# A change to a kernel

A Trainium2 kernel in raw Bass. Each change is traced through the code before it is run; then its result is given, and at the end why.

## The inputs

From the reference program:

~~~python
D_MODEL = 1024
BATCH = 1
SEQ = 256
DEPTH = 2
GRID_W = 64
CTX_LEN = 256
N_MIXERS = 4
EPS = 1e-6
ROPE_THETA = 10000.0
Q_BLOCK = 128
FNET_GROUPS = 8
FNET_GROUP_DIM = D_MODEL // FNET_GROUPS
DIFF_HEAD_DIM = 64
DIFF_HEADS = D_MODEL // (2 * DIFF_HEAD_DIM)
HGRN_EXPAND = 128
HGRN_HEADS = D_MODEL // HGRN_EXPAND
HGRN_HEAD_V = D_MODEL // HGRN_HEADS
HGRN_FORGET_DIM = HGRN_HEADS * HGRN_EXPAND
HGRN_CHUNK = 64
GQA_HEAD_DIM = 128
GQA_Q_HEADS = D_MODEL // GQA_HEAD_DIM
GQA_KV_HEADS = 2
GQA_GROUP = GQA_Q_HEADS // GQA_KV_HEADS
D_FF = -(-8 * D_MODEL // (3 * 256)) * 256
N_FNET_LAYERS = len(range(0, DEPTH, N_MIXERS))
N_DIFF_LAYERS = len(range(1, DEPTH, N_MIXERS))
N_HGRN_LAYERS = len(range(2, DEPTH, N_MIXERS))
N_GQA_LAYERS = len(range(3, DEPTH, N_MIXERS))
DEPTH_2 = 1
D_MIX = D_MODEL
D_LRU = D_MIX // 2
LRU_HEADS = 8
LRU_HEAD_DIM = D_LRU // LRU_HEADS
CONV_WIDTH = 4
LRU_C = 8.0
D_GLA = D_MIX - D_LRU
GLA_HEADS = 4
GLA_DV = D_GLA // GLA_HEADS
TOP_K = 2
def setup_inputs(seed=0):
    out = dict(first_inputs(seed))
    for name, value in second_inputs(seed + 1).items():
        if name != "x":
            out[name + "_2"] = value
    return out
def setup_inputs(seed=0):
    import zlib
    import numpy as np
    out = dict(_drawn_inputs(seed))
    spreads = {}
    factors = {'diff_q_gain': 3.458,
     'diff_k_gain': 4.78,
     'lru_br_2': 18.485,
     'lru_bi_2': 3.961,
     'gla_ba_2': 8.0,
     'b_coarse_2': 8.0,
     'b_fine_2': 8.0,
     'diff_subln_gain': 2.671}
    for name, (base, spread) in spreads.items():
        noise = np.random.default_rng([zlib.crc32(name.encode()), seed]).standard_normal(out[name].shape)
        drawn = base * np.exp(spread * noise) if base else spread * noise
        out[name] = __import__('jax').numpy.asarray(drawn.astype(out[name].dtype))
    for name, factor in factors.items():
        out[name] = (out[name] * factor).astype(out[name].dtype)
    return out
~~~

## The kernel

This version passes the check below. Parts that the changes do not touch are left out, as marked.

~~~python
import math
from contextlib import ExitStack
import numpy as np
import concourse.bass as bass
from concourse import mybir
F32 = mybir.dt.float32
F32R = mybir.dt.float32r
I32 = mybir.dt.int32
U32 = mybir.dt.uint32
ALU = mybir.AluOpType
ACT = mybir.ActivationFunctionType
AX = mybir.AxisListType.X
P = 128
D = 1024
KC = 8
L = 256
L2 = 512
# ... lines 18 to 20 left out
NP = NE // 2
EPS = 1e-6
LAM_INIT = 0.8 - 0.6 * math.exp(-0.3 * 1)
BW = 2048
# ... lines 25 to 31 left out
NCOL = 0
# ... lines 33 to 36 left out
KAT = {}
NCON = 0
# ... lines 39 to 46 stand in the diff
for _n, _k in ROPE:
    RAT[_n] = (NRO, NRO + _k)
    NRO += _k
# ... lines 50 to 53 left out
NSM = 0
# ... lines 55 to 61 left out
for _l in range(2):
    SPLIT += [("fin", _l, b) for b in range(22)] + [("fout", _l, half, kb) for half in range(2) for kb in range(6)]
    if _l == 0:
        SPLIT += [("din", b) for b in DIN] + [("dout", b) for b in range(4)]
SPLIT += [("win", b) for b in WIN] + [("wout", b) for b in range(4)]
# ... lines 67 to 78 stand in the diff
NPRE = len(STREAM)
MOE = []
# ... lines 81 to 87 left out
NBLK = len(STREAM)
# ... lines 89 to 93 left out
class Signal:
    def __init__(self, sem, events):
        self.sem, self.value, self.count, self.total = sem, {}, 0, len(events)
# ... lines 97 to 99 left out
    def at(self, *name):
        return self.sem, self.value[name]
    def up(self, *name):
        self.count += 1
        assert self.value[name] == self.count, name
        return self.sem, 1
    def end(self):
        return self.sem, self.total
class Chain:
    def __init__(self, sem):
        self.sem, self.count = sem, 0
    def up(self):
        self.count += 1
# ... lines 113 to 119 stand in the diff
            return ctx.enter_context(nc.sbuf_tensor(name, shape, dt))
        def sem(name):
            return ctx.enter_context(nc.semaphore(name))
        def signal(name, events):
            return Signal(sem(name), events)
        ring = sb("ring", [P, RING, BW])
        cols = sb("cols", [P, NCOL])
        cons = sb("cons", [P, NCON])
        small = sb("small", [P, NSM])
        wa2 = sb("wa2", [16, 256])
        xT = sb("xT", [P, KC, L2])
        rst = sb("rst", [P, 2, L2])
        tmp = sb("tmp", [P, 4, L2])
        mod = sb("mod", [P, 3, 96])
# ... lines 134 to 137 left out
        tiny = sb("tiny", [P, 256])
# ... lines 139 to 141 left out
        def own(name, shape, dt=F32):
            g = nc.sbuf_tensor(name, shape, dt)
            stage.append(g)
            return g.__enter__()
        def give_back(keep=0):
            while len(stage) > keep:
# ... lines 148 to 158 stand in the diff
        NSP = (2, 4)
        stage_sum = []
        def ffn_memory(layer):
            n = FN[layer]
            FH.append((own(f"Hh{layer}", [P, KC, n], F32R), own(f"Hl{layer}", [P, KC, n], F32R)))
# ... lines 164 to 170 left out
        AH = (own("Hh", [P, KC, L2], F32R), own("Hl", [P, KC, L2], F32R))
        A4 = own("heads4", [P, 4, 2, L], F32R)
        give_back(4)
        att = own("att", [P, 15872])
        give_back(2)
        ffn_memory(1)
        XH = (own("Hh2", [P, KC, L], F32R), own("Hl2", [P, KC, L], F32R))
        XM = (own("Mh", [P, KC, L], F32R), own("Ml", [P, KC, L], F32R))
        wls = own("wls", [P, 2, KC * 16], F32R)
        mx = own("mx", [P, 14608])
        give_back()
        hM = sb("hTm", [P, KC, L])
        Sw = sb("Sw", [P, NP, L])
# ... lines 184 to 189 left out
        bank = [twin[i // 2][:, (i % 2) * 512:(i % 2 + 1) * 512] for i in range(8)]
        def part(mem, off, *shape):
            n = int(np.prod(shape))
            v = mem[:, off:off + n]
            if len(shape) == 2:
                return v.rearrange("p (a b) -> p a b", a=shape[0])
            if len(shape) == 3:
                return v.rearrange("p (a b c) -> p a b c", a=shape[0], b=shape[1])
            return v
        def chunks(v):
            v = v.rearrange("p a b c -> p (a b c)") if len(v.shape) == 4 else v.rearrange("p a b -> p (a b)")
            return v[:, 0:KC * L2].rearrange("p (k n) -> p k n", k=KC)
        def flat(v):
            return v.rearrange("p a b -> p (a b)")
        def col(name, i=0, n=1):
            a = CAT[name][0] + i
            return cols[:, a:a + n]
# ... lines 207 to 210 left out
        def rop(name):
            return rope[:, RAT[name][0]:RAT[name][1]]
        def modcol(layer, s, chunk6, c):
            o = s * 48 + chunk6 * 8 + c
            return mod[:, layer, o:o + 1]
        eps = lcol[:, 60:61]
# ... lines 217 to 223 stand in the diff
        NORM_A = {}
        for r in range(6):
            for s in range(len(NORM_STREAMS[r])):
# ... lines 227 to 238 stand in the diff
            slot = n % RING if i < 0 else (NPRE + i % RING2) % RING if i % RING2 < RING else i % RING2
            uses[slot] = uses.get(slot, 0) + 1
# ... lines 241 to 271 left out
        s_wmm = signal("weight_products", events)
        s_cond = signal("conditions_ready", [("c0",), ("c2",)])
        s_zero = signal("cleared", [("cact",), ("eps",), ("pick",), ("lx",), ("sT",)])
        events = []
        for n, (layer, s) in enumerate(SETS):
# ... lines 277 to 281 left out
        s_arow = signal("ada_rows", [(n,) for n in range(9)])
        s_adat = signal("ada_columns", [(n,) for n in range(9)])
# ... lines 284 to 304 stand in the diff
        s_hid = signal("ffn_hidden", [(ly, k) for ly in range(2) for k in range(FC)])
        halves = [(ly, half, k) for ly in range(2) for half in range(2) for k in range(FC)]
# ... lines 307 to 380 left out
        d_wbc = signal("d_weights_wide", [(x,) for x in range(NE)])
        d_sil = signal("d_gates", [(x, f) for x in range(NE) for f in range(4)])
# ... lines 383 to 391 stand in the diff
        rotA, rotB = part(att, 8192, 2, 512), part(att, 9216, 2, 512)
        diag = part(att, 8192, 8, P)
        usq = part(att, 10240, 512)
        uy, usin, uz = (part(att, 10752 + 1024 * i, 2, 512) for i in range(3))
        WT = part(att, 10240, 6, 512)
# ... lines 397 to 401 left out
        rope = part(att, 14848, NRO)
# ... lines 403 to 461 left out
        def sync(e):
            def used(tag):
                if tag[0] == "ada":
                    signal = s_adv if tag[1] == 1 else s_adam
                    e.wait_ge(*signal.at(3 * tag[1] + tag[2], tag[3]))
# ... lines 467 to 472 stand in the diff
                    used(STREAM[n - RING])
                elif i == RING:
                    e.wait_ge(*s_mxx.end())
                elif i >= RING2:
# ... lines 477 to 484 stand in the diff
            e.dma_start(out_d, hM[:, :, 0:L]).then_inc(s_out, 16)
            e.wait_ge(s_out, 16)
        def pe(e):
            def ada_rows(n, ks):
                layer, s = SETS[n]
                for k in ks:
                    tag = ("ada", layer, s, k)
                    w = block_of(tag)
                    e.wait_ge(*landed(tag))
                    if k == 0 and n:
                        e.wait_ge(*s_arow.at(n - 1))
                    for g in range(4):
                        t = e.matmul(bank[7][32 * g:32 * g + 32, :], cact[:, 1 if layer == 2 else 0, k, :], w[:, g * 512:(g + 1) * 512],
                                     start=k == 0, stop=k == 7)
                    t.then_inc(*s_adam.up(n, k))
# ... lines 500 to 506 left out
            def ada_cols(n):
                e.wait_ge(*s_arow.at(n))
                if n:
                    e.wait_ge(*s_mod.at(n - 1, 0 if n > 6 else 1))
# ... lines 511 to 526 stand in the diff
                e.wait_ge(*s_log.at(m, 1))
                return [w[:, m % 2, 0:width(tag)].rearrange("p (k c) -> p k c", k=k) for w in (whi, wlo)]
            def mm3(out, w, x, start, stop, swap=False):
                for n, (i, j) in enumerate(((0, 0), (0, 1), (1, 0))):
# ... lines 531 to 603 stand in the diff
                        ws = parts(("fin", layer, 2 * bp + what), KC)
# ... lines 605 to 619 left out
                for half in range(2):
                    for kb in range(6):
                        kn = 4 if kb < 5 else 2
                        ws = parts(("fout", layer, half, kb), kn)
# ... lines 624 to 1068 left out
            def up(p):
                for i in range(2):
                    x = 2 * p + i
                    e.wait_ge(*d_selv.at(x))
                    e.wait_ge(*d_cta.at("comb"))
                    if p:
                        e.wait_ge(*d_hid.at(2 * p - 2, 3))
                    e.matmul(bank[4 + i][:, 0:L], selb[0:NE, :], combT[0:NE, :], start=True, stop=True).then_inc(*d_selp.up(x))
                all_tokens(p, "eg")
                all_tokens(p, "eu")
# ... lines 1079 to 1099 left out
        def act(e):
            at = [0]
            def split(upto):
                while at[0] < min(upto, 4 * len(SPLIT)):
                    m, h = divmod(at[0], 4)
                    at[0] += 1
                    w, hi, _ = quarter(m, h)
                    if h == 0:
                        e.wait_ge(*landed(SPLIT[m]))
                        if m >= 2:
                            e.wait_ge(*s_wmm.at("done", m - 2))
                    e.activation(hi, w, ACT.Copy).then_inc(*s_hi.up(m, h))
            def arow_of(i):
                e.wait_ge(*s_adam.at("rows", i))
# ... lines 1114 to 1135 stand in the diff
                            e.wait_ge(*modulated(layer, s, chunk6))
# ... lines 1137 to 1175 stand in the diff
                for bp in range(11):
                    for what in range(2):
                        split(4 * (BLK["fin", layer, 2 * bp + what] + 2))
                        for m in range(2):
                            if what == 0:
                                e.wait_ge(*s_wmm.at("fin", layer, 2 * bp, m))
# ... lines 1182 to 1186 left out
                for half in range(2):
                    pairs_done = 0
                    for kb in range(6):
                        kn = 4 if kb < 5 else 2
                        m = BLK["fout", layer, half, kb]
                        for kk in range(kn):
                            while pairs_done < min(FC, 4 * kb + kk + nsp):
# ... lines 1194 to 1196 left out
                                if k >= nsp:
                                    e.wait_ge(*s_wmm.at("fout", layer, half, k - nsp))
                                elif half:
                                    e.wait_ge(*s_wmm.at("fend", layer, 0, 3))
# ... lines 1201 to 1207 stand in the diff
            squares(2, lambda c: e.wait_ge(*s_fx.at(0, c, 1)))
            root(2)
            high(2)
            arow_of(6)
            def keep_unit(u):
                what, b, pr = UNITS[u]
                dst = (qT if what == "q" else kT)[:, 2 * b:2 * b + 2, pr * L:(pr + 1) * L]
                e.wait_ge(*s_ut.at(u))
                e.activation(dst, bank[6 + u % 2][:, :].rearrange("p (h n) -> p h n", h=2), ACT.Copy).then_inc(*s_uk.up(u))
            for u in range(12):
# ... lines 1218 to 1222 left out
                e.activation(usum[:, 8 * (u % 2):8 * (u % 2) + 8], usum[:, 8 * (u % 2):8 * (u % 2) + 8], ACT.Sqrt, bias=eps,
                             scale=1.0 / 64).then_inc(*s_uroot.up(u))
                if u >= 2:
                    keep_unit(u - 2)
            def exps(j):
# ... lines 1228 to 1230 left out
                for c in range(2):
                    t = e.activation(pbufs[j % 3][:, c, :], score_bank(j)[:, c * L2:(c + 1) * L2], ACT.Exp, bias=mneg[:, 2 * j + c:2 * j + c + 1],
                                     accum_out=esum[:, 2 * j + c:2 * j + c + 1])
# ... lines 1234 to 1415 left out
        def pool(e):
            e.memset(cact[:, :, :, :], 0.0).then_inc(*s_zero.up("cact"))
            e.memset(eps, EPS).then_inc(*s_zero.up("eps"))
# ... lines 1419 to 1422 left out
            e.memset(pick[:, 1, 2:32], 0.0).then_inc(*s_zero.up("pick"))
            at = [0]
            def split(upto):
                while at[0] < min(upto, len(SPLIT)):
                    m = at[0]
                    at[0] += 1
# ... lines 1429 to 1434 stand in the diff
            e.wait_ge(*s_tab.at("scaled"))
# ... lines 1436 to 1490 left out
        own_v = Chain(sem("dve_own"))
# ... lines 1492 to 1508 left out
        def dve(e):
            at = [0]
            def split(upto):
                while at[0] < min(upto, 4 * len(SPLIT)):
                    m, h = divmod(at[0], 4)
                    at[0] += 1
                    if h != 1:
                        w, hi, lo = quarter(m, h)
                        e.wait_ge(*s_hi.at(m, h))
                        e.tensor_tensor(lo, w, hi.bitcast(F32), ALU.subtract).then_inc(*s_lov.up(m, h))
            def mods(n):
                layer, half = SETS[n]
                e.wait_ge(*s_adat.at(n))
                pv = bank[6][:, 0:32].rearrange("p (j g s) -> p s g j", j=4, g=4)
                for s in range(1 if layer == 2 else 2):
                    o = s * 48 + half * 16
                    e.tensor_tensor(mod[:, layer, o:o + 16].rearrange("p (g j) -> p g j", g=4), pv[:, s, :, :],
                                    col(f"ada{layer}", half * 16, 16).rearrange("p (g j) -> p g j", g=4), ALU.add).then_inc(*s_mod.up(n, s))
            def weigh(p, s):
# ... lines 1528 to 1538 left out
                else:
# ... lines 1540 to 1559 stand in the diff
                e.reciprocal(rst[:, 0, 0:n], rst[:, 0, 0:n]).then_inc(*own_v.up())
                e.wait_ge(*own_v.now())
                pair = 1 <= r < 5
                def low(c):
                    layer, chunk6 = NORM_MOD[r]
                    hi, lo = NORM_DST[r]
                    for s, (a, b) in enumerate(NORM_STREAMS[r]):
                        e.wait_ge(*s_nh.at(r, c, s))
                        e.scalar_tensor_tensor(lo[:, c, a:b], NORM_SQ[r][:, c, a:b], modcol(layer, s, chunk6, c), hi[:, c, a:b].bitcast(F32),
                                               ALU.add, ALU.subtract).then_inc(*s_nl.up(r, c, s))
                for c in range(KC):
                    for s, (a, b) in enumerate(NORM_STREAMS[r]):
                        y = (hM if r == 6 else NORM_SQ[r])[:, c, a:b]
                        e.scalar_tensor_tensor(y, xT[:, c, a:b], NORM_A[r, s][:, c:c + 1], rst[:, 0, a:b], ALU.mult, ALU.mult).then_inc(*s_ny.up(r, c, s))
                    if pair and c:
                        low(c - 1)
# ... lines 1576 to 1595 stand in the diff
                e.wait_ge(*s_fna.at(c))
# ... lines 1597 to 1608 stand in the diff
                        split(4 * (BLK["fin", layer, 2 * bp + what] + 2))
                        for m in range(2):
                            if what == 1:
                                e.wait_ge(*s_wmm.at("fin", layer, 2 * bp + 1, m))
# ... lines 1613 to 1617 left out
                for half in range(2):
                    pairs_done = 0
                    for kb in range(6):
# ... lines 1621 to 1631 left out
                        if kb == 5:
                            for q in range(4):
                                c = half * 4 + q
                                e.wait_ge(*s_wmm.at("fend", layer, half, q))
                                for s in range(ns):
                                    r = slice(s * L, (s + 1) * L)
                                    e.scalar_tensor_tensor(xT[:, c, r], bank[c % 6][:, r], modcol(layer, s, 5, c), xT[:, c, r],
                                                           ALU.mult, ALU.add).then_inc(*s_fx.up(layer, c, s))
            def ada_fin(p, m):
                weigh(p, m)
                if m and p in (10, 18):
                    mods(2 + p // 8)
            def ada_fout(j, kk):
                if j < 2 and kk % 2:
                    weigh(22 + j, kk // 2)
# ... lines 1647 to 1653 stand in the diff
            lr = rop("lamrow").rearrange("p (a b) -> p a b", a=4)
            e.wait_ge(s_rope_in, 16)
            e.tensor_tensor(tiny[:, 0:64], lr[:, 0, :], lr[:, 1, :], ALU.mult).then_inc(*own_v.up())
            e.tensor_tensor(tiny[:, 64:128], lr[:, 2, :], lr[:, 3, :], ALU.mult).then_inc(*own_v.up())
            e.wait_ge(*own_v.now())
            e.tensor_reduce(lcol[:, 0:2], tiny[:, 0:128].rearrange("p (a b) -> p a b", a=2), AX, ALU.add).then_inc(*s_lam.up("sum"))
            e.tensor_scalar(sgc, col("sg"), 1.0 - LAM_INIT, None, ALU.mult).then_inc(*s_lam.up("sg"))
# ... lines 1661 to 2042 left out
        def dve_dense(e):
            def select(x):
                e.tensor_copy(selb[0:NE, :], ident[0:NE, x:x + 1].to_broadcast([NE, P])).then_inc(*d_selv.up(x))
            for p in range(NP):
# ... lines 2047 to 2051 left out
                for i in range(2):
# ... lines 2053 to 2056 left out
                    for f in range(4):
                        dst = hide[:, p % 2, i, f, :]
# ... lines 2059 to 2075 left out
        @block.tensor
        def _(e):
# ... lines 2078 to 2097 stand in the diff
    put("tri", np.triu(np.ones((P, P)), 1))
    put("iota", np.tile(np.arange(8) - 99.0, (P, 1)))
    sel = np.zeros((P, 8))
# ... lines 2101 to 2104 left out
def rotation():
# ... lines 2106 to 2109 left out
    a = a.astype(np.float64).reshape(2, P, 32).transpose(1, 0, 2)
    return np.concatenate([np.cos(a), np.cos(a)], 2), np.concatenate([-np.sin(a), np.sin(a)], 2)
def kernel(**inputs):
    import concourse.bacc as bacc
    from concourse.bass_utils import run_bass_kernel_spmd
# ... lines 2115 to 2124 stand in the diff
    def rowblock(m, r, n, h):
        return m[r * 512:r * 512 + n * P, h * 512:(h + 1) * 512].reshape(n, P, 512).transpose(1, 0, 2).reshape(P, -1)
    wblk = np.zeros((NBLK, P, BW), np.float32)
    for n, t in enumerate(STREAM):
        if t[0] == "ada":
# ... lines 2130 to 2146 left out
    cols = np.zeros((P, NCOL), np.float32)
    def put(name, a):
        cols[:, CAT[name][0]:CAT[name][1]] = np.ascontiguousarray(a).reshape(-1, P).T
# ... lines 2150 to 2167 left out
    rope = np.zeros((P, NRO), np.float32)
# ... lines 2169 to 2177 left out
    small = np.zeros((P, NSM), np.float32)
# ... lines 2179 to 2184 left out
    for name, src in (("wr", "lru_wr_2"), ("wi", "lru_wi_2")):
        a = np.zeros((P, 4, P), np.float32)
        for h in range(8):
            r = slice(64 * (h % 2), 64 * (h % 2) + 64)
# ... lines 2189 to 2197 stand in the diff
~~~

## The check

Each version is built for the chip and then run in the instruction-level simulator with its race detector on. The run must end, and the outputs must be finite and agree with the reference within bounds. A version can fail by a data race, a semaphore race, a deadlock, NaN or inf, wrong values, a read of memory that it has not written, or a refusal by the build. The simulator fills memory that was never written with NaN and refuses most reads of bytes that still belong to an earlier tile.

## Change 1, to the kernel above

~~~diff
--- before.py
+++ after.py
@@ -39,8 +39,7 @@
 for _n, _k in CONS:
     KAT[_n] = (NCON, NCON + _k)
     NCON += _k
-FOUR = [("cdsd", 256), ("cl", 512), ("nsl", 512)]
-FAT = {"cdsd": (0, 256), "cl": (256, 768), "nsl": (768, 1280)}
+NDFT = 768
 ROPE = [("lamrow", 256), ("qgain", 256), ("kgain", 256), ("cosr", 128), ("sinr", 128)]
 RAT = {}
 NRO = 0
@@ -67,12 +66,14 @@
 BLK = {t: m for m, t in enumerate(SPLIT)}
 def width(tag):
     return BW // 2 if tag[0] == "fout" and tag[3] == 5 else BW
-STREAM = [("ada", 0, s, k) for s in range(3) for k in range(8)]
+STREAM = [("ada", 0, 0, k) for k in range(8)]
 _first = BLK["fin", 0, 0]
 for _m, _t in enumerate(SPLIT):
     STREAM.append(_t)
     if 1 <= _m - _first <= 24:
         STREAM.append(("ada", 1) + divmod(_m - _first - 1, 8))
+    if _t in (("fnet", 1), ("fnet", 3)):
+        STREAM += [("ada", 0, (_t[1] + 1) // 2, k) for k in range(8)]
     for _s, _after in enumerate((("din", DIN[0]), ("fin", 1, 0), ("win", WIN[0]))):
         if _t == _after:
             STREAM += [("ada", 2, _s, k) for k in range(8)]
@@ -113,7 +114,7 @@
         return self.sem, 1
     def now(self):
         return self.sem, self.count
-def program(nc, wblk, cols_d, cons_d, small_d, wa2_d, xin_d, dft_d, rope_d, out_d):
+def program(nc, wblk, cols_d, cons_d, small_d, wa2_d, xin_d, xnat_d, dft_d, rope_d, out_d):
     ctx = ExitStack()
     with ctx:
         def sb(name, shape, dt=F32):
@@ -148,11 +149,14 @@
                 stage.pop().__exit__(None, None, None)
         whi = own("whi", [P, 2, BW], F32R)
         wlo = own("wlo", [P, 2, BW], F32R)
-        hT = own("hT", [P, KC, L2])
-        U = own("U", [P, 4, KC, 256])
-        dft = own("dft", [P, 1280])
         yh = own("yh", [P, KC, L2], F32R)
         yl = own("yl", [P, KC, L2], F32R)
+        xnat = own("xnat", [P, 4, D])
+        Z = own("Z", [P, KC, 2, 256])
+        fs = own("fs", [P, 4, 256])
+        fsum = own("fsum", [P, 2, 2, 256])
+        qsum = own("qsum", [P, 2, 2, 127])
+        dft = own("dft", [P, NDFT])
         give_back(2)
         FN = (L2, L)
         FH, FHID, FHSP, FSIL = [], [], [], []
@@ -217,7 +221,7 @@
         ident, ones = con("ident"), con("ones")
         LAT, CX = (0, L), (L, L2)
         NORM_N = (L2, L2, L2, L, L, L, L)
-        NORM_SQ = (chunks(U), chunks(FHID[0]), part(att, 0, KC, L2), chunks(FHID[1]), part(mx, 0, KC, L2), chunks(Sw), chunks(Sw))
+        NORM_SQ = (None, chunks(FHID[0]), part(att, 0, KC, L2), chunks(FHID[1]), part(mx, 0, KC, L2), chunks(Sw), chunks(Sw))
         NORM_STREAMS = ((LAT, CX), (LAT, CX), (LAT, CX), (LAT,), (LAT,), (LAT,), (LAT,))
         NORM_MOD = ((0, 0), (0, 3), (1, 0), (1, 3), (2, 0), (2, 3), None)
         NORM_GAIN = (("ng", 0), ("ng", 8), ("ng", 16), ("ng", 24), ("gmix", 0), ("gffn", 0), ("gfin", 0))
@@ -227,12 +231,13 @@
                 o = 8 * len(NORM_A)
                 NORM_A[r, s] = amod[:, o:o + 8]
         NORM_A[6, 0] = col("gfin", 0, 8)
-        NORM_DST = (hT, FH[0], AH, FH[1], XH, hM, hM)
-        SUM_BANK = (5, 5, 3, 5, 3, 5, 4)
+        NORM_DST = (None, FH[0], AH, FH[1], XH, hM, hM)
+        SUM_BANK = (None, 5, 3, 5, 3, 5, 4)
         s_ring = [sem(f"ring{i}_landed") for i in range(RING2)]
         s_cols, s_cons, s_x = sem("cols_landed"), sem("cons_landed"), sem("x_landed")
         s_dft, s_small, s_wa2, s_out = sem("dft_landed"), sem("small_landed"), sem("wa2_landed"), sem("out_stored")
         s_rope_in = sem("rope_landed")
+        s_tile = [sem(f"tile{t}_landed") for t in range(4)]
         slots, landings, uses = {}, {}, {}
         for n in range(NBLK):
             i = n - NPRE
@@ -284,21 +289,28 @@
         s_mod = signal("modulation", [(n, s) for n in range(9) for s in range(1 if n >= 6 else 2)])
         def modulated(layer, s, chunk6):
             return s_mod.at(3 * layer + chunk6 // 2, s)
-        s_sqa = signal("squares_act", [(r, c) for r in range(7) for c in range(0, KC, 2)])
-        s_sqv = signal("squares_dve", [(r, c) for r in range(7) for c in range(1, KC, 2)])
-        s_sum = signal("sums", [(r,) for r in range(7)])
-        s_root = signal("roots", [(r,) for r in range(7)])
-        triples = [(r, c, s) for r in range(7) for c in range(KC) for s in range(len(NORM_STREAMS[r]))]
+        s_sqa = signal("squares_act", [(r, c) for r in range(1, 7) for c in range(0, KC, 2)])
+        s_sqv = signal("squares_dve", [(r, c) for r in range(1, 7) for c in range(1, KC, 2)])
+        s_sum = signal("sums", [(r,) for r in range(1, 7)])
+        s_root = signal("roots", [(r,) for r in range(1, 7)])
+        triples = [(r, c, s) for r in range(1, 7) for c in range(KC) for s in range(len(NORM_STREAMS[r]))]
         s_ny = signal("normed", triples)
         s_nh = signal("normed_high", [t for t in triples if t[0] < 6])
         s_nl = signal("normed_low", [t for t in triples if 1 <= t[0] < 5])
-        BEFORE = {1: ("fnet", 3, 1), 2: ("fend", 0, 1, 3), 3: ("dout", 3), 4: ("fend", 1, 1, 3), 5: ("wout", 3)}
-        s_d1 = signal("dft_channels", [(i,) for i in range(16)])
-        s_d1a = signal("dft_channels_kept_act", [(i,) for i in range(1, 16, 2)])
-        s_d1v = signal("dft_channels_kept_dve", [(i,) for i in range(0, 16, 2)])
-        s_d2 = signal("dft_tokens", [(g,) for g in range(KC)])
-        s_d2h = signal("dft_tokens_high", [(g,) for g in range(KC)])
-        s_d2l = signal("dft_tokens_low", [(g,) for g in range(KC)])
+        BEFORE = {2: ("fend", 0, 1, 3), 3: ("dout", 3), 4: ("fend", 1, 1, 3), 5: ("wout", 3)}
+        s_xsum = signal("token_squares", [(t,) for t in range(4)])
+        s_xroot = signal("token_roots", [(0,)])
+        s_fs = signal("token_waves_scaled", [(t,) for t in range(4)])
+        s_a0 = signal("fnet_scales", [(0,)])
+        s_d1 = signal("dft_tokens", [(c,) for c in range(KC)])
+        s_za = signal("spectrum_scaled_act", [(c,) for c in range(0, KC, 2)])
+        s_zv = signal("spectrum_scaled_dve", [(c,) for c in range(1, KC, 2)])
+        s_dc = signal("spectrum_shifted", [(c,) for c in range(KC)])
+        s_d2 = signal("dft_channels", [(c,) for c in range(KC)])
+        s_d2q = signal("dft_sines_kept", [(c,) for c in range(KC)])
+        s_d2s = signal("dft_joined", [(c,) for c in range(KC)])
+        s_d2h = signal("dft_high", [(c,) for c in range(KC)])
+        s_d2l = signal("dft_low", [(c,) for c in range(KC)])
         s_fna = signal("fnet_out", [(c,) for c in range(KC)])
         s_fnx = signal("fnet_added", [(c, s) for c in range(KC) for s in range(2)])
         s_sil = signal("ffn_gates", [(ly, bp, m) for ly in range(2) for bp in range(11) for m in range(2)])
@@ -383,9 +395,18 @@
         d_hid = signal("d_hidden", [(x, f) for x in range(NE) for f in range(4)])
         d_hw = signal("d_hidden_weighted", [(x, f) for x in range(NE) for f in range(4)])
         ada_sums = [tmp.rearrange("p a n -> p (a n)"), stage_sum[0][:, :]]
-        cl = dft[:, 256:768].rearrange("p (t n) -> p t n", t=2)
-        nsl = dft[:, 768:1280].rearrange("p (t n) -> p t n", t=2)
-        cdsd = dft[:, 0:256]
+        cd, sd = dft[:, 0:P], dft[:, P:2 * P]
+        fbase = dft[:, 256:768].rearrange("p (t n) -> p t n", t=2)
+        xsq, xrec = tiny[:, 0:4], tiny[:, 4:8]
+        zflat = Z.rearrange("p c s n -> p (c s n)")
+        FIRST = (0, 1, 2, 3, 4, 5, 0, 1)
+        SECOND = (2, 3, 4, 5, 0, 1, 2, 3)
+        def cosines(c):
+            return bank[SECOND[c]][:, 0:258].rearrange("p (s n) -> p s n", s=2)
+        def sines(c):
+            return bank[SECOND[c]][:, 258:512].rearrange("p (s n) -> p s n", s=2)
+        def fnet_bank(c):
+            return bank[(c + 4) % 5]
         kT = part(att, 0, KC, L2)
         qT = part(att, 4096, KC, L)
         vt = part(att, 6144, 2, 4, 256)
@@ -467,6 +488,8 @@
                 else:
                     e.wait_ge(*s_lov.at(BLK[tag], 3))
                     e.wait_ge(*s_log.at(BLK[tag], 1))
+            for t in range(4):
+                e.dma_start(xnat[:, t, :], xnat_d[:, t, :]).then_inc(s_tile[t], 16)
             for n, tag in enumerate(STREAM):
                 i = n - NPRE
                 if n >= RING and i < RING:
@@ -477,8 +500,9 @@
                     e.wait_ge(*s_rel.at(*STREAM[n - RING2]))
                 w = width(tag)
                 e.dma_start(block_of(tag)[:, 0:w], wblk[n, :, 0:w]).then_inc(landed(tag)[0], 16)
-                if n == 7:
-                    e.dma_start(dft[:, :], dft_d).then_inc(s_dft, 16)
+                if n == 17:
+                    e.dma_start(xT[:, :, :], xin_d).then_inc(s_x, 16)
+                if n == 30:
                     e.dma_start(small[:, :], small_d).then_inc(s_small, 16)
                     e.dma_start(wa2[:, :], wa2_d).then_inc(s_wa2, 16)
             e.wait_ge(*s_ny.end())
@@ -511,16 +535,17 @@
                 for j in range(4):
                     t = e.matmul(bank[6][:, 8 * j:8 * j + 8], arow[:, j * P:(j + 1) * P], con("sel"), start=True, stop=True)
                 t.then_inc(*s_adat.up(n))
-            def sums(r):
+            def sums(r, cs=range(KC)):
                 n = NORM_N[r]
                 out = bank[SUM_BANK[r]][:, 0:n]
-                for c in range(KC):
+                for c in cs:
                     if c % 2:
                         e.wait_ge(*s_sqv.at(r, c))
                     else:
                         e.wait_ge(*s_sqa.at(r, c))
                     t = e.matmul(out, ones, NORM_SQ[r][:, c, 0:n], start=c == 0, stop=c == KC - 1)
-                t.then_inc(*s_sum.up(r))
+                if cs[-1] == KC - 1:
+                    t.then_inc(*s_sum.up(r))
             def parts(tag, k):
                 m = BLK[tag]
                 e.wait_ge(*s_lov.at(m, 3))
@@ -531,73 +556,75 @@
                     a, b = (x[i], w[j]) if swap else (w[i], x[j])
                     t = e.matmul(out, a, b, start=start and n == 0, stop=stop and n == 2)
                 return t
-            e.wait_ge(*s_cond.at("c2"))
-            e.wait_ge(s_cons, 16)
-            ada_rows(0, range(4))
-            sums(0)
-            ada_rows(0, range(4, 8))
-            ada_cols(0)
-            e.wait_ge(s_dft, 16)
-            for t4 in range(4):
-                for g2 in range(4):
-                    i = 4 * t4 + g2
-                    b = bank[i % 5]
-                    if i >= 5:
-                        if (i - 5) % 2:
-                            e.wait_ge(*s_d1a.at(i - 5))
-                        else:
-                            e.wait_ge(*s_d1v.at(i - 5))
-                    for m in range(2):
-                        g = 2 * g2 + m
-                        e.wait_ge(*s_nh.at(0, g, t4 // 2))
-                        t = e.matmul(b[:, m * 256:(m + 1) * 256], hT[:, g, t4 * P:(t4 + 1) * P], cdsd, start=True, stop=True)
-                    t.then_inc(*s_d1.up(i))
-                ada_rows(1, (2 * t4, 2 * t4 + 1))
-            for g in range(KC):
-                i = 16 + g
-                b = bank[i % 5]
-                if g < 5:
-                    if (i - 5) % 2:
-                        e.wait_ge(*s_d1a.at(i - 5))
+            def spectrum(c):
+                if c >= 6:
+                    if c % 2:
+                        e.wait_ge(*s_zv.at(c - 6))
                     else:
-                        e.wait_ge(*s_d1v.at(i - 5))
-                else:
-                    e.wait_ge(*s_d2l.at(g - 5))
+                        e.wait_ge(*s_za.at(c - 6))
                 for s in range(2):
                     for t2 in range(2):
-                        i1 = 4 * (2 * s + t2) + g // 2
-                        if i1 % 2:
-                            e.wait_ge(*s_d1a.at(i1))
-                        else:
-                            e.wait_ge(*s_d1v.at(i1))
-                        for r, f in ((0, cl), (1, nsl)):
-                            t = e.matmul(b[:, s * L:(s + 1) * L], U[:, 2 * s + t2, g, r * P:(r + 1) * P], f[:, t2, :],
-                                         start=t2 == 0 and r == 0, stop=t2 == 1 and r == 1)
-                t.then_inc(*s_d2.up(g))
-                if g == 0:
+                        if c == 0:
+                            e.wait_ge(*s_fs.at(2 * s + t2))
+                        t = e.matmul(bank[FIRST[c]][:, s * L:(s + 1) * L], xnat[:, 2 * s + t2, c * P:(c + 1) * P], fs[:, 2 * s + t2, :],
+                                     start=t2 == 0, stop=t2 == 1)
+                t.then_inc(*s_d1.up(c))
+            def channels(c):
+                e.wait_ge(*s_dc.at(c))
+                held = c + 2
+                if held < KC:
+                    if held % 2:
+                        e.wait_ge(*s_zv.at(held))
+                    else:
+                        e.wait_ge(*s_za.at(held))
+                else:
+                    e.wait_ge(*s_d2s.at(c - 6))
+                e.matmul(cosines(c), cd, Z[:, c, :, 127:256], start=True, stop=True)
+                e.matmul(sines(c), sd, Z[:, c, :, 0:127], start=True, stop=True).then_inc(*s_d2.up(c))
+            e.wait_ge(*s_cond.at("c2"))
+            spectrum(0)
+            spectrum(1)
+            ada_rows(0, range(2))
+            spectrum(2)
+            spectrum(3)
+            ada_rows(0, range(2, 4))
+            spectrum(4)
+            spectrum(5)
+            ada_rows(0, range(4, 8))
+            e.wait_ge(s_cons, 16)
+            ada_cols(0)
+            spectrum(6)
+            spectrum(7)
+            for c in range(KC):
+                channels(c)
+            MODS = {0: (1, range(3)), 1: (1, range(3, 6)), 2: (1, range(6, 8)), 4: (2, range(2)), 5: (2, range(2, 5)), 6: (2, range(5, 8))}
+            for c in range(KC):
+                b, m = c // 2, c % 2
+                ws = parts(("fnet", b), KC)
+                if c == 0:
+                    e.wait_ge(*s_d2s.at(2))
+                if c >= 5:
+                    e.wait_ge(*s_fna.at(c - 5))
+                for k in range(KC):
+                    if c == 0:
+                        e.wait_ge(*s_d2l.at(k))
+                    t = mm3(fnet_bank(c)[:, :], [w[:, k, m * P:(m + 1) * P] for w in ws], [yh[:, k, :], yl[:, k, :]], k == 0, k == KC - 1)
+                t.then_inc(*s_wmm.up("fnet", b, m))
+                if c in MODS:
+                    ada_rows(*MODS[c])
+                if c == 3:
                     ada_cols(1)
-                ada_rows(2, (g,))
+                if c == 6:
+                    sums(1, range(4))
             ada_cols(2)
-            for b in range(4):
-                ws = parts(("fnet", b), KC)
-                for m in range(2):
-                    c = 2 * b + m
-                    i = 24 + c
-                    if c < 5:
-                        e.wait_ge(*s_d2l.at(c + 3))
-                    else:
-                        e.wait_ge(*s_fna.at(c - 5))
-                    for k in range(KC):
-                        if c == 0:
-                            e.wait_ge(*s_d2l.at(k))
-                        t = mm3(bank[i % 5][:, :], [w[:, k, m * P:(m + 1) * P] for w in ws], [yh[:, k, :], yl[:, k, :]], k == 0, k == KC - 1)
-                    t.then_inc(*s_wmm.up("fnet", b, m))
+            sums(1, range(4, KC))
             def ffn(layer, around, after_chunk, after_block):
                 n = FN[layer]
                 H, hsp = FH[layer], FHSP[layer]
                 last = len(NORM_STREAMS[2 * layer + 1]) - 1
                 around(0)
-                sums(2 * layer + 1)
+                if layer:
+                    sums(2 * layer + 1)
                 around(1)
                 for bp in range(11):
                     for what in range(2):
@@ -1114,22 +1141,22 @@
                 if i:
                     e.wait_ge(*s_adat.at(i - 1))
                 e.activation(arow[:, :], bank[7][:, :], ACT.Copy).then_inc(*s_arow.up(i))
+            def square(r, c, ready):
+                n = NORM_N[r]
+                ready(c)
+                e.activation(NORM_SQ[r][:, c, 0:n], xT[:, c, 0:n], ACT.Square).then_inc(*s_sqa.up(r, c))
             def squares(r, ready):
-                n = NORM_N[r]
                 if r in BEFORE:
                     e.wait_ge(*s_wmm.at(*BEFORE[r]))
                 for c in range(0, KC, 2):
-                    ready(c)
-                    e.activation(NORM_SQ[r][:, c, 0:n], xT[:, c, 0:n], ACT.Square).then_inc(*s_sqa.up(r, c))
+                    square(r, c, ready)
             def root(r):
                 n = NORM_N[r]
                 e.wait_ge(*s_sum.at(r))
-                if r == 0:
-                    e.wait_ge(*s_zero.at("eps"))
                 e.activation(rst[:, 0, 0:n], bank[SUM_BANK[r]][:, 0:n], ACT.Sqrt, bias=eps, scale=1.0 / D).then_inc(*s_root.up(r))
             def high(r):
                 layer, chunk6 = NORM_MOD[r]
-                dst = NORM_DST[r] if r in (0, 5) else NORM_DST[r][0]
+                dst = NORM_DST[r] if r == 5 else NORM_DST[r][0]
                 for c in range(KC):
                     for s, (a, b) in enumerate(NORM_STREAMS[r]):
                         if c == 0:
@@ -1137,39 +1164,63 @@
                         e.wait_ge(*s_ny.at(r, c, s))
                         e.activation(dst[:, c, a:b], NORM_SQ[r][:, c, a:b], ACT.Identity, bias=modcol(layer, s, chunk6, c)).then_inc(*s_nh.up(r, c, s))
             e.dma_start(cols[:, :], cols_d).then_inc(s_cols, 16)
+            e.dma_start(dft[:, :], dft_d).then_inc(s_dft, 16)
             e.dma_start(cons[:, :], cons_d).then_inc(s_cons, 16)
-            e.dma_start(xT[:, :, :], xin_d).then_inc(s_x, 16)
             e.wait_ge(*s_zero.at("cact"))
             e.wait_ge(s_cols, 16)
             e.activation(cact[:, 0, :, 0:2], col("cond0", 0, 16).rearrange("p (k s) -> p k s", s=2), ACT.Silu).then_inc(*s_cond.up("c0"))
             e.activation(cact[:, 1, :, 0:1], col("cond2", 0, 8).rearrange("p (k s) -> p k s", s=1), ACT.Silu).then_inc(*s_cond.up("c2"))
-            squares(0, lambda c: e.wait_ge(s_x, 16) if c == 0 else None)
-            root(0)
+            for t in range(4):
+                e.wait_ge(s_tile[t], 16)
+                e.activation(zflat[:, t * D:(t + 1) * D], xnat[:, t, :], ACT.Square, accum_out=xsq[:, t:t + 1]).then_inc(*s_xsum.up(t))
+            e.wait_ge(*s_zero.at("eps"))
+            e.wait_ge(*s_xsum.end())
+            e.activation(xsq, xsq, ACT.Sqrt, bias=eps, scale=1.0 / D).then_inc(*s_xroot.up(0))
             arow_of(0)
-            high(0)
-            for i in range(16):
-                if i % 2:
-                    e.wait_ge(*s_d1.at(i))
-                    e.activation(U[:, i // 4, 2 * (i % 4):2 * (i % 4) + 2, :], bank[i % 5][:, :].rearrange("p (m n) -> p m n", m=2),
-                                 ACT.Copy).then_inc(*s_d1a.up(i))
-                if i == 15:
-                    arow_of(1)
-            for g in range(KC):
-                e.wait_ge(*s_d2.at(g))
-                e.activation(yh[:, g, :], bank[(16 + g) % 5][:, :], ACT.Copy).then_inc(*s_d2h.up(g))
-                if g == 7:
-                    arow_of(2)
+            def keep_sines(c):
+                e.wait_ge(*s_d2.at(c))
+                if c >= 2:
+                    e.wait_ge(*s_d2s.at(c - 2))
+                e.activation(qsum[:, c % 2, :, :], sines(c), ACT.Copy).then_inc(*s_d2q.up(c))
+            def high_fnet(c):
+                e.wait_ge(*s_d2s.at(c))
+                e.activation(yh[:, c, :], fsum[:, c % 2, :, :].rearrange("p s n -> p (s n)"), ACT.Copy).then_inc(*s_d2h.up(c))
+            e.wait_ge(*s_a0.at(0))
+            for c in range(KC):
+                if c % 2 == 0:
+                    e.wait_ge(*s_d1.at(c))
+                    for s in range(2):
+                        t = e.activation(Z[:, c, s, :], bank[FIRST[c]][:, s * L:(s + 1) * L], ACT.Copy, scale=NORM_A[0, s][:, c:c + 1])
+                    t.then_inc(*s_za.up(c))
+                if c >= 3:
+                    keep_sines(c - 3)
+                if c >= 4:
+                    high_fnet(c - 4)
+                if c == 6:
+                    split(4)
+            for c in range(5, KC):
+                keep_sines(c)
+                high_fnet(c - 1)
+            high_fnet(KC - 1)
             for c in range(KC):
                 if c % 2 == 0:
                     split(4 * (c // 2 + 2))
                 e.wait_ge(*s_wmm.at("fnet", c // 2, c % 2))
                 if c >= 4:
                     e.wait_ge(*s_fnx.at(c - 4, 1))
-                e.activation(tmp[:, c % 4, :], bank[(24 + c) % 5][:, :], ACT.Identity, bias=col("fb", c)).then_inc(*s_fna.up(c))
+                e.activation(tmp[:, c % 4, :], fnet_bank(c)[:, :], ACT.Identity, bias=col("fb", c)).then_inc(*s_fna.up(c))
+                if c == 2:
+                    arow_of(1)
+                if c == 6:
+                    arow_of(2)
+                if c >= 4:
+                    for a in {4: (0,), 5: (2,), 6: (), 7: (4, 6)}[c]:
+                        square(1, a, lambda a: e.wait_ge(*s_fnx.at(a, 1)))
             def ffn(layer, ready, after_norm, after_fin, after_block):
                 n = FN[layer]
                 hid, hsp, sil = FHID[layer], FHSP[layer], FSIL[layer]
-                squares(2 * layer + 1, ready)
+                if layer:
+                    squares(2 * layer + 1, ready)
                 root(2 * layer + 1)
                 high(2 * layer + 1)
                 after_norm()
@@ -1201,7 +1252,7 @@
                                 e.activation(hsp[:, k % nsp, 0, 0:n], hid[:, k, 0:n], ACT.Copy).then_inc(*s_hph.up(layer, half, k))
                             split(4 * (m + 1) + (kk + 1) * (4 // kn))
                         after_block(6 * half + kb)
-            ffn(0, lambda c: [e.wait_ge(*s_fnx.at(c, s)) for s in (1,)], lambda: None,
+            ffn(0, None, lambda: None,
                 lambda p: arow_of(2 + p // 8) if p in (8, 16) else None, lambda j: arow_of(5) if j == 2 else None)
             e.wait_ge(*s_wmm.at(*BEFORE[2]))
             e.dma_start(rope, rope_d).then_inc(s_rope_in, 16)
@@ -1429,6 +1480,11 @@
                     w, hi, lo = quarter(m, 1)
                     e.wait_ge(*s_hi.at(m, 1))
                     e.tensor_tensor(lo, w, hi.bitcast(F32), ALU.subtract).then_inc(*s_log.up(m, 1))
+            for c in range(KC):
+                e.wait_ge(*s_d2h.at(c))
+                e.tensor_tensor(yl[:, c, :], fsum[:, c % 2, :, :].rearrange("p s n -> p (s n)"), yh[:, c, :].bitcast(F32), ALU.subtract).then_inc(*s_d2l.up(c))
+                if c == 4:
+                    split(1)
             split(BLK["din", 0] + 1)
             e.wait_ge(s_rope_in, 16)
             e.tensor_scalar(rop("qgain"), rop("qgain"), 0.125, None, ALU.mult).then_inc(*s_tab.up("scaled"))
@@ -1540,20 +1596,26 @@
                     t = e.scalar_tensor_tensor(ada_sums[s], w, c, ada_sums[s], ALU.mult, ALU.add)
                 if s:
                     t.then_inc(*s_adv.up(n, k))
+            def square(r, c, ready):
+                n = NORM_N[r]
+                ready(c)
+                e.tensor_tensor(NORM_SQ[r][:, c, 0:n], xT[:, c, 0:n], xT[:, c, 0:n], ALU.mult).then_inc(*s_sqv.up(r, c))
             def squares(r, ready):
-                n = NORM_N[r]
                 if r in BEFORE:
                     e.wait_ge(*s_wmm.at(*BEFORE[r]))
                 for c in range(1, KC, 2):
-                    ready(c)
-                    e.tensor_tensor(NORM_SQ[r][:, c, 0:n], xT[:, c, 0:n], xT[:, c, 0:n], ALU.mult).then_inc(*s_sqv.up(r, c))
+                    square(r, c, ready)
             def gains(r):
                 layer, chunk6 = NORM_MOD[r]
                 name, o = NORM_GAIN[r]
                 for s in range(len(NORM_STREAMS[r])):
                     e.wait_ge(*modulated(layer, s, chunk6 + 1))
                     m = mod[:, layer, s * 48 + chunk6 * 8 + 8:s * 48 + chunk6 * 8 + 16]
-                    e.scalar_tensor_tensor(NORM_A[r, s], m, 1.0, col(name, o, 8), ALU.add, ALU.mult).then_inc(*own_v.up())
+                    t = e.scalar_tensor_tensor(NORM_A[r, s], m, 1.0, col(name, o, 8), ALU.add, ALU.mult)
+                    if r:
+                        t.then_inc(*own_v.up())
+                if r == 0:
+                    t.then_inc(*s_a0.up(0))
             def normed(r):
                 n = NORM_N[r]
                 e.wait_ge(*s_root.at(r))
@@ -1576,20 +1638,44 @@
                 if pair:
                     low(KC - 1)
             e.wait_ge(s_cols, 16)
-            squares(0, lambda c: e.wait_ge(s_x, 16) if c == 1 else None)
+            e.wait_ge(s_dft, 16)
+            e.wait_ge(*s_xroot.at(0))
+            e.reciprocal(xrec, xsq).then_inc(*own_v.up())
+            e.wait_ge(*own_v.now())
+            for t in range(4):
+                e.tensor_scalar(fs[:, t, :], fbase[:, t % 2, :], xrec[:, t:t + 1], None, ALU.mult).then_inc(*s_fs.up(t))
             mods(0)
             gains(0)
-            normed(0)
-            for i in range(16):
-                if i % 2 == 0:
-                    e.wait_ge(*s_d1.at(i))
-                    e.tensor_copy(U[:, i // 4, 2 * (i % 4):2 * (i % 4) + 2, :], bank[i % 5][:, :].rearrange("p (m n) -> p m n", m=2)).then_inc(*s_d1v.up(i))
-            for g in range(KC):
-                e.wait_ge(*s_d2h.at(g))
-                e.tensor_tensor(yl[:, g, :], bank[(16 + g) % 5][:, :], yh[:, g, :].bitcast(F32), ALU.subtract).then_inc(*s_d2l.up(g))
-                if g == 0:
-                    mods(1)
-            mods(2)
+            def join(c):
+                out, p, q = fsum[:, c % 2, :, :], cosines(c), qsum[:, c % 2, :, :]
+                e.wait_ge(*s_d2q.at(c))
+                if c >= 2:
+                    e.wait_ge(*s_d2l.at(c - 2))
+                e.tensor_copy(out[:, :, 0:129:128], p[:, :, 0:129:128])
+                e.tensor_tensor(out[:, :, 1:128], p[:, :, 1:128], q, ALU.subtract)
+                e.tensor_tensor(out[:, :, 129:256], p[:, :, 1:128][:, :, ::-1], q[:, :, ::-1], ALU.add).then_inc(*s_d2s.up(c))
+            e.wait_ge(*s_a0.at(0))
+            for c in range(KC):
+                if c % 2:
+                    e.wait_ge(*s_d1.at(c))
+                    for s in range(2):
+                        t = e.tensor_scalar(Z[:, c, s, :], bank[FIRST[c]][:, s * L:(s + 1) * L], NORM_A[0, s][:, c:c + 1], None, ALU.mult)
+                    t.then_inc(*s_zv.up(c))
+                    e.wait_ge(*s_zv.at(c))
+                else:
+                    e.wait_ge(*s_za.at(c))
+                shift = mod[:, 0, :].rearrange("p (s x) -> p s x", s=2)[:, :, c:c + 1]
+                e.scalar_tensor_tensor(Z[:, c, :, 127:128], shift, math.sqrt(2.0), Z[:, c, :, 127:128], ALU.mult, ALU.add).then_inc(*s_dc.up(c))
+                if c >= 3:
+                    join(c - 3)
+                if c == 6:
+                    split(4)
+            for c in range(5, KC):
+                join(c)
+            split(8)
+            mods(1)
+            e.wait_ge(*s_mod.at(1, 1))
+            e.wait_ge(s_x, 16)
             for c in range(KC):
                 if c % 2 == 0:
                     split(4 * (c // 2 + 2))
@@ -1597,12 +1683,16 @@
                 for s in range(2):
                     r = slice(s * L, (s + 1) * L)
                     e.scalar_tensor_tensor(xT[:, c, r], tmp[:, c % 4, r], modcol(0, s, 2, c), xT[:, c, r], ALU.mult, ALU.add).then_inc(*s_fnx.up(c, s))
+                if c % 2:
+                    square(1, c, lambda c: e.wait_ge(*s_fnx.at(c, 1)))
+            mods(2)
             def ffn(layer, ready, after_fin, after_k):
                 n = FN[layer]
                 ns = n // L
                 hid, hsp, sil = FHID[layer], FHSP[layer], FSIL[layer]
                 gains(2 * layer + 1)
-                squares(2 * layer + 1, ready)
+                if layer:
+                    squares(2 * layer + 1, ready)
                 normed(2 * layer + 1)
                 for bp in range(11):
                     for what in range(2):
@@ -1647,7 +1737,7 @@
                 if (j, kk) == (5, 0):
                     mods(5)
             e.wait_ge(*s_zero.at("cact"))
-            ffn(0, lambda c: e.wait_ge(*s_fnx.at(c, 1)), ada_fin, ada_fout)
+            ffn(0, None, ada_fin, ada_fout)
             gains(2)
             squares(2, lambda c: e.wait_ge(*s_fx.at(0, c, 1)))
             normed(2)
@@ -2078,20 +2168,16 @@
             pe(e)
 def constants():
     f = np.zeros((P, NCON), np.float32)
-    dft = np.zeros((P, 1280), np.float32)
     def put(name, a):
-        m, at = (dft, FAT[name]) if name in FAT else (f, KAT[name])
-        m[:, at[0]:at[1]] = np.asarray(a, np.float64).reshape(P, -1)
+        f[:, KAT[name][0]:KAT[name][1]] = np.asarray(a, np.float64).reshape(P, -1)
     put("ident", np.eye(P))
     j = np.arange(P)
     ang = 2 * np.pi * (np.outer(j, j) % P) / P
-    put("cdsd", np.concatenate([np.cos(ang), np.sin(ang)], 1))
-    l = np.arange(L)
-    ang = 2 * np.pi * (np.outer(l, l) % L) / L
+    n = np.arange(L)[:, None]
     s = 1.0 / math.sqrt(L * P)
-    tile = lambda a: a.reshape(2, P, L).transpose(1, 0, 2)
-    put("cl", tile(np.cos(ang) * s))
-    put("nsl", tile(-np.sin(ang) * s))
+    wave = lambda f, k: f(2 * np.pi * (n * k[None] % L) / L) * s
+    waves = np.concatenate([wave(np.sin, np.arange(1, 128)), wave(np.cos, np.arange(129))], 1)
+    dft = np.concatenate([np.cos(ang), np.sin(ang), waves.reshape(2, P, 256).transpose(1, 0, 2).reshape(P, -1)], 1).astype(np.float32)
     put("ones", np.ones((P, P)))
     put("causal", np.kron(np.eye(2), np.triu(np.ones((64, 64)))))
     put("slot", np.tile(np.arange(64), (P, 1)))
@@ -2115,10 +2201,10 @@
     w = {k: np.asarray(v) for k, v in inputs.items()}
     nc = bacc.Bacc("TRN2", target_bir_lowering=False, num_devices=1)
     shapes = {"wblk": (NBLK, P, BW), "cols": (P, NCOL), "cons": (P, NCON), "small": (P, NSM), "wa2": (16, 256),
-              "xin": (P, KC, L2), "dft": (P, 1280), "rope": (P, NRO)}
+              "xin": (P, KC, L2), "xnat": (P, 4, D), "dft": (P, NDFT), "rope": (P, NRO)}
     ap = {k: nc.dram_tensor("in_" + k, s, F32, kind="ExternalInput").ap() for k, s in shapes.items()}
     out = nc.dram_tensor("out_0", (P, KC, L), F32, kind="ExternalOutput").ap()
-    program(nc, ap["wblk"], ap["cols"], ap["cons"], ap["small"], ap["wa2"], ap["xin"], ap["dft"], ap["rope"], out)
+    program(nc, ap["wblk"], ap["cols"], ap["cons"], ap["small"], ap["wa2"], ap["xin"], ap["xnat"], ap["dft"], ap["rope"], out)
     def colblock(m, b):
         k = m.shape[0] // P
         return m[:, b * 256:(b + 1) * 256].reshape(k, P, 256).transpose(1, 0, 2).reshape(P, -1)
@@ -2189,9 +2275,11 @@
             a[r, h // 2, r] = w[src][0, h]
         puts(name, a.reshape(P, -1))
     cons, dft = constants()
-    xin = np.concatenate([w["x"][0].reshape(L, KC, P), w["ctx"][0].reshape(L, KC, P)], 0).transpose(2, 1, 0)
+    tokens = np.concatenate([w["x"][0], w["ctx"][0]], 0)
+    xin = tokens.reshape(L2, KC, P).transpose(2, 1, 0)
+    xnat = tokens.reshape(4, P, D).transpose(1, 0, 2)
     arrays = {"in_wblk": wblk, "in_cols": cols, "in_cons": cons, "in_dft": dft, "in_rope": rope, "in_small": small,
-              "in_wa2": np.ascontiguousarray(w["gla_wa2_2"][0]), "in_xin": np.ascontiguousarray(xin)}
+              "in_wa2": np.ascontiguousarray(w["gla_wa2_2"][0]), "in_xin": np.ascontiguousarray(xin), "in_xnat": np.ascontiguousarray(xnat)}
     r = run_bass_kernel_spmd(nc, [arrays], core_ids=[0])
     got = r.results[0]["out_0"]
     return np.ascontiguousarray(got.transpose(2, 1, 0).reshape(1, L, D))
~~~

### Trace

1. Hunks in order.
- Constants: `FOUR`/`FAT` go; `NDFT = 768`.
- `STREAM`: layer-0 ada sets 1 and 2 move behind `("fnet",1)` and `("fnet",3)`.
- `program` gains `xnat_d`.
- Staging: `hT`, `U` go; `xnat`, `Z`, `fs`, `fsum`, `qsum` come; `yh`, `yl` move first.
- Norm tables and signals: r = 0 goes; `BEFORE[1]` goes; new signals for waves, spectrum and joins.
- Views: `cd`, `sd`, `fbase`, `xsq`, `xrec`, bank tables `FIRST`, `SECOND`, `fnet_bank`.
- sync: `xnat` DMAs first, `xT` at n = 17, `small` at n = 30.
- PE: `spectrum`, `channels`, a new fnet loop with ada rows and `sums(1)` woven in.
- ACT, Pool and DVE: the matching halves. Host: new `dft`, `xnat`.

2. Mathematics. `waves` holds sin 1..127 in columns 0..126 and cos 0..128 in 127..255. `spectrum` sums tokens into [feature, frequency]; `fs` carries 1/rms per token and `NORM_A[0, s]` the gain per feature. The shift is constant over tokens, so only cos 0 gets it: 256/sqrt(256·128) = 1.41421, which is `math.sqrt(2.0)`, added at column 127. For l = 1..127 the result is p − q; l = 0 and 128 are p alone; l = 129 pairs with 127 and so on, p + q reversed. That is cos·cos − sin·sin, as the old `cl`/`nsl` gave. The values agree.

3. Shapes. `cosines` is 2·129 = 258 columns, `sines` 2·127 = 254, in all 512: one bank. `Z[:, c, :, 127:256]` is 129 wide and `0:127` is 127 wide. `dft` is 256 + 2·256 = 768. `zflat` is 8·2·256 = 4096 = 4·1024. The staging shrinks (85 KiB to about 77 KiB), so space is no issue.

4. First values. Who writes `xsq` before the Sqrt? Four Squares with `accum_out`, then `e.wait_ge(*s_xsum.end())`, and the `eps` wait beside it. DVE waits `s_xroot`, writes `xrec`, waits `own_v.now()`, then scales `fbase`, having waited `s_dft`. PE waits `s_fs.at(2 * s + t2)` for c = 0, covering `xnat` transitively through ACT's `s_tile` waits. `cd`/`sd` reach PE through `s_dc`, downstream of DVE's `s_dft` wait. `con("sel")` follows `e.wait_ge(s_cons, 16)`. All closed.

5. `Z` holds the Squares' dump first. Can DVE's odd chunks overwrite while ACT still dumps? DVE passed `s_xroot`, behind all four `s_xsum`. Closed. `NORM_A[0, s]` is written twice, with the increment on the second only; VectorE is strict FIFO by the Trainium skill's PSUM page, and both readers wait `s_a0`. DVE's column-127 update waits `s_zv` or `s_za` for the same c.

6. Bank reuse. `FIRST` = 0..5,0,1: c = 6 waits `s_za.at(0)`, c = 7 `s_zv.at(1)`. `SECOND` = 2,3,4,5,0,1,2,3: c = 0 needs bank 2 free of spectrum 2, `held` = 2; c = 4 needs bank 0 free of spectrum 6, `held` = 6; c = 6 waits `s_d2s.at(0)`, c = 7 `s_d2s.at(1)`. Fnet banks are 4,0,1,2,3,4,0,1: c = 0 waits `s_d2s.at(2)` for bank 4, then all `s_d2l`, hence every join; c = 5..7 wait `s_fna.at(c - 5)`. Bank 5 for `sums(1)` was last read by join 3. In one bank ACT takes sines first; DVE waits `s_d2q`, so the two never meet there.
Does the second `start=True` in a bank hurt? The PSUM page of the Trainium skill says it clears bits, not data, over the bank. In `spectrum` the s = 0 half has finished; in `channels` each product is single. No partial sum is lost.

7. `fsum` and `qsum` are two deep. `join(c)` waits `s_d2l.at(c - 2)`, and Pool's subtract waits `s_d2h(c)`, so both readers are done. `keep_sines(c)` waits `s_d2s.at(c - 2)`. Only the third join instruction increments; in-order VectorE covers the first two. Each join instruction has at most one PSUM input; Pool touches SBUF only.

8. Deadlock in the pipeline, by hand. DVE c = 3: `zv(3)`, `dc(3)`, `join(0)` needs `d2q(0)`: ACT c = 3 `keep_sines(0)` needs `d2(0)`: PE needs `dc(0)` and `za(2)`, and spectra 6, 7 before it need `za(0)`, `zv(1)`. All earlier. Middle: ACT c = 6 needs `d2(3)`: `dc(3)`, `zv(5)`; DVE issues `zv(5)` before `join(2)`, whose `d2l(0)` follows ACT c = 4. DVE c = 6 `split(4)` follows ACT's at c = 6. Last: `join(7)` needs `d2l(5)`; Pool after c = 4 runs `split(1)` needing `s_hi(0,1)`, given at ACT c = 6. ACT c = 5 of the tail needs `zv(7)`, issued by DVE before `join(4)`. No cycle.

9. Deadlock in the fnet loop. DVE runs `split(8)` and then stops in `mods(1)` until PE finishes c = 3. PE c = 0..3 needs only blocks 0 and 1, split by DVE `split(8)`, ACT `split(8)` at c = 0, and Pool. `ada_cols(1)` needs `arow_of(1)` at ACT c = 2, which needs rows 6, 7 after PE c = 2. ACT's `split(12)` there needs `done` of block 0. PE c = 4 needs DVE's `split(12)` at its c = 2, after `mods(1)`; that follows. At PE c = 6 `sums(1, range(4))` needs ACT's square 2 at c = 5 and DVE's square 3, both fed by outputs up to c = 5. `ada_cols(2)` needs `arow_of(2)` at ACT c = 6, after rows of set 2. Signal order also matches: rows n = 0, 1, 2; `s_sqa` 0, 2, 4, 6; `s_sqv` 1, 3, 5, 7.

10. Ring order. `RING` is left out. Block n waits for use of block n − RING. With RING = 8, n = 17 waits fnet 1 (index 9), whose splits need no `xT`; n = 27 waits fnet 3 (index 19), split at DVE c = 4 before PE c = 6 needs rows 5..7. RING = 4 gives n = 18 waiting ada row 4 of set 1, consumed after PE c = 1. `xT` at n = 17 therefore lands before DVE's `e.wait_ge(s_x, 16)` can block anything.

11. Overlay after `give_back(2)`. `FH[0]` now lies on `yh`/`yl`, and the early squares of r = 1 go to `FHID[0]`, beyond them, while PE still reads `yh`/`yl`. The order within lines 164 to 170 is left out, but everything past `yl` (`xnat`, `Z`, `fs`, `fsum`, `qsum`, `dft`) has had its last reader before PE's first fnet product ends, since that waits every `s_d2l`. DVE's first square waits `s_fna(1)`; ACT's first comes after `s_wmm` of c = 4. `high(1)` writes `FH[0]` after `s_sum(1)`, whose matmul follows all fnet products on PE. The removed `BEFORE[1]` wait is covered.

12. Legality. `ACT.Copy` with a [P, 1] scale and no bias fits ACTIVATE's per-partition scale. The reversed slices `[:, :, ::-1]` make step −1 patterns; the VectorE page of the Trainium skill names step ±1 as a legal access for its modes. Whether the slice notation accepts a negative step is not shown; the step itself is an ordinary signed element step.

13. The riskiest new access is the early write into `FHID[0]`, closed by PE's wait on `s_d2l.at(k)` for all k at c = 0. The residual doubt is the negative slice at build time and unseen users of removed names. No fault was found, so the forecast is a pass.

Verdict before the run: it passes the check (chance of passing: 80 in 100).

### Result

The version passed the check. It also gave the right result on a Trainium2 chip.

## Why change 1 passed

A near version failed with a data race:

~~~text
RaceCondition: Single-core race (core 0)
READ(mod) without proper synchronization with prior op WRITE(mod) which is DVE instruction #56, but this READ is only synchronized with DVE instructions through #55.
Prior Instruction I-3159 : DVE TensorTensor wait:S[ada_columns]>=2 out=[dt.float32@mod_set+16:[[288, 128], [1, 16]]] in=[dt.float32@twin3_set:[[1024, 128], [2, 4], [8, 4]], dt.float32@cols_set+16:[[268, 128], [1, 16]]] op=AluOpType.add  update:S[modulation]++1
[cut]
~~~

From that version to this one:

~~~diff
--- before.py
+++ after.py
@@ -1675,4 +1675,5 @@
             split(8)
             mods(1)
+            e.wait_ge(*s_mod.at(1, 1))
             e.wait_ge(s_x, 16)
             for c in range(KC):
~~~

The easiest place to break is the residual add. `mods(1)` writes layer 0's `mod` from column 16. A few lines on, the same engine reads `modcol(0, s, 2, c)`, which starts at 16. `e.wait_ge(*s_mod.at(1, 1))` orders the two; as the later of set 1's two increments, it covers both streams.

The near version lacks only that line. Its message names the write: `mod_set+16`, waiting `ada_columns` at 2 and raising `modulation`, which is `mods(1)` for s = 0. The reader is unnamed; it is likely the `scalar_tensor_tensor` for c = 0, s = 0. No other wait orders the pair: `split(8)` at c = 0 does nothing more, and `s_fna.at(0)` depends on PE work whose DVE inputs all precede `mods(1)`.

Before the change, `mods(1)` stood at `if g == 0:`, ahead of seven more `s_d2l` increments, which PE awaited before the fnet products. So `s_fna` came after it.

The deciding rule comes from the Trainium skill's VectorE page: the DRAIN makes no same-engine read-after-write safe, and a semaphore does. The page also lists one intervening VectorE instruction as removing the stale read on the chip, and `mods(1)` for s = 1 stands between this write and its reader. The message is stricter and still asks for the semaphore.

The trace in hindsight. The pass was reached with a gap: no step tests `mod` read right after `mods(1)`. Step 9 meets `mods(1)` only as a place where DVE "stops", and step 13 names `FHID[0]` as riskiest. Steps 4 and 5 did test other same-engine hand-offs, through `own_v.now()` and `s_zv`. Steps 6 to 9 decided the forecast: their bank tables, two-deep buffers and increment order recount correctly. Step 10 rested on the unprinted `RING`, and step 11 on the unprinted layout of lines 164 to 170. The result settles step 12's doubt over the reversed slices and step 13's over removed names.

To carry over. When a VectorE write moves to just before its VectorE reader, check that a wait on that write's own increment or on that of a later VectorE compute instruction, or an explicit drain, stands between them. A wait on other engines counts only if their work depended on something DVE did at or after the write.
